# A change to a kernel

A Trainium2 kernel in Tile. Each change is traced through the code before it is run; then its result is given, and at the end why.

## The reference

~~~python
import numpy as np
def setup_inputs():
    B, S, D = 8, 2048, 2048
    return {
        "x": np.random.randn(B, S, D).astype(np.float32),
        "w": np.random.randn(D, D).astype(np.float32),
    }
def reference(x, w):
    cs = np.cumsum(x, axis=1)
    diff = cs - np.concatenate([np.zeros((cs.shape[0], 1, cs.shape[2]), dtype=np.float32), cs[:, :-1, :]], axis=1)
    return np.matmul(diff, w).astype(np.float32)
import numpy as _np_drawn
_drawn = setup_inputs
def setup_inputs():
    _np_drawn.random.seed(236103818)
    return _drawn()
~~~

## The kernel

This version passes the check below.

~~~python
from contextlib import ExitStack
import concourse.bass as bass
import concourse.tile as tile
from concourse import bass_isa, bass_utils, mybir
from concourse._compat import with_exitstack
from concourse.bass import ds, ts
@with_exitstack
def kernel_body(
    ctx: ExitStack,
    tc: tile.TileContext,
    x: bass.AP,
    w: bass.AP,
    out: bass.AP,
):
    nc = tc.nc
    P = 128
    B, S, D = x.shape
    M = B * S
    K = D
    N = D
    KO = K // P
    KH = KO // 2
    NH = N // 2
    NB = 512
    f16 = mybir.dt.float16
    bf16 = mybir.dt.bfloat16
    f32 = mybir.dt.float32
    ADD = mybir.AluOpType.add
    SUB = mybir.AluOpType.subtract
    MUL = mybir.AluOpType.mult
    MAX = mybir.AluOpType.max
    AX = mybir.AxisListType
    COPY = mybir.ActivationFunctionType.Copy
    ABS = mybir.ActivationFunctionType.Abs
    TOP = 2048.0
    ROW = 4000.0
    TINY = 1e-34
    EARLY = 3
    PLAIN = EARLY + 1
    KQ = KO // 4
    x2 = x.rearrange("b s d -> (b s) d")
    out2 = out.rearrange("b s d -> (b s) d")
    const = ctx.enter_context(tc.tile_pool(name="const", bufs=1))
    W = [const.tile([P, 4 * NH], f32, name=f"W{k}") for k in range(KH)]
    whole = [t.rearrange("p (a h n) -> p a h n", a=2, h=2) for t in W]
    pieces = [
        t.bitcast(f16).rearrange("p (i n j c) -> p i j n c", i=4, j=2, c=NB) for t in W
    ]
    B11, T1, B12, T2, B21, T3, B22, T4 = (
        [p[:, i // 2, i % 2] for p in pieces] for i in range(8)
    )
    wmax = const.tile([P, 2 * KO], f32, name="wmax")
    wred = const.tile([P, 1], f32, name="wred")
    uw = const.tile([P, 1], f32, name="uw")
    uinv = const.tile([P, 1], f32, name="uinv")
    fin = ctx.enter_context(tc.tile_pool(name="fin", bufs=2))
    small = ctx.enter_context(tc.tile_pool(name="small", bufs=6))
    xtpool = ctx.enter_context(tc.tile_pool(name="xT", bufs=2))
    psum = ctx.enter_context(tc.tile_pool(name="ps", bufs=1, space=bass.MemoryType.PSUM))
    def bank(i):
        return psum.tile([P, NB], f32, name=f"b{i}")
    def bring(t):
        xf = fin.tile([P, K], f32, name="fin")
        return xf, nc.sync.dma_start(xf, x2[ds(t * P, P), :])
    def measure(xf, waste):
        m = small.tile([P, 1], f32, name="m")
        return m, nc.scalar.activation(
            waste.bitcast(f16), xf, ABS, scale=1.0 / ROW, accum_out=m
        )
    def invert(m):
        s = small.tile([P, 1], f32, name="s")
        nc.vector.tensor_scalar(m, m, TINY, None, MAX)
        return s, nc.vector.reciprocal(s, m)
    def narrow(xf, s):
        xh = xf.bitcast(f16)[:, :K]
        return xh, nc.scalar.activation(xh, xf, COPY, scale=s)
    def place(t):
        if t % 2 == 0:
            return [xtpool.tile([P, KO, P], f16, name="xT")]
        return [xtpool.tile([P, KH, P], f16, name=f"xT{h}") for h in range(2)]
    def turn_over(xT, xh):
        n = K // len(xT)
        return [
            nc.sync.dma_start_transpose(a, xh[:, ds(i * n, n)])
            for i, a in enumerate(xT)
        ][-1]
    def prepare(t, waste, xf=None):
        if xf is None:
            xf, _ = bring(t)
        else:
            nc.sync.dma_start(xf, x2[ds(t * P, P), :])
        m, _ = measure(xf, waste)
        s, _ = invert(m)
        xh, _ = narrow(xf, s)
        xT = place(t)
        turn_over(xT, xh)
        return m, xT
    with tc.tile_pool(name="ring", bufs=7) as ring, tc.tile_pool(
        name="o", bufs=6
    ) as opool, tc.tile_pool(name="first", bufs=1) as first:
        eye = first.tile([P, P], bf16, name="eye")
        number = [first.tile([P, P], f32, name=f"number{i}") for i in range(3)]
        nc.vector.memset(number[0], 1.0)
        nc.vector.tensor_tensor_scan(
            number[1], number[0], number[0], 0.0, MUL, ADD
        )
        nc.vector.transpose(number[2], number[1])
        for i in range(0, P, 32):
            own = ds(i, 32)
            nc.vector.tensor_scalar(
                eye[own, :],
                number[1][own, :],
                number[2][own, i : i + 1],
                None,
                mybir.AluOpType.is_equal,
            )
        xP = first.tile([P, EARLY, KO, P], bf16, name="xP")
        def resting(q, r):
            return whole[KH - 1 - q][:, r // 2, 1, ds(r % 2 * NB, NB)]
        def load_x(q):
            for r in range(EARLY):
                nc.sync.dma_start(
                    resting(q, r), x2[ds(r * P, P), ds(q * KQ * P, KQ * P)]
                )
        def turn(t, xf, i):
            v = bank(6 + i % 2).bitcast(bf16)[:, :NB]
            xb = ring.tile([P, NB], bf16, name="xb", bufs=3)
            nc.vector.tensor_copy(xb, xf)
            for kk in range(KQ):
                at = ds(kk * P, P)
                nc.tensor.transpose(v[:, at], xb[:, at], eye)
            t = t.rearrange("p k m -> p (k m)")
            if i % 2 == 0:
                nc.scalar.copy(t, v)
            else:
                nc.vector.tensor_copy(t, v)
        def turn_x(q):
            for r in range(EARLY):
                turn(xP[:, r, ds(q * KQ, KQ), :], resting(q, r), q * EARLY + r)
        wb = {}
        def fetch(h, ko):
            wt = whole[ko % KH][:, ko // KH, h, :]
            nc.sync.dma_start(wt, w[ds(ko * P, P), ds(h * NH, NH)])
        def taken(h, ko):
            wt = whole[ko % KH][:, ko // KH, h, :]
            i = h * KO + ko
            b = wb[h, ko] = ring.tile([P, NH], bf16, name="wb")
            nc.scalar.copy(b, wt)
            engine = nc.vector
            engine.tensor_reduce(
                wmax[:, i : i + 1], wt, AX.X, MAX, apply_absolute_value=True
            )
        def plain(h, r, ko):
            for n in range(NH // NB):
                nc.tensor.matmul(
                    ps[r][n],
                    xP[:, r, ko, :],
                    wb[h, ko][:, ds(n * NB, NB)],
                    start=(ko == 0),
                    stop=(ko == KO - 1),
                )
        def put(c, rows, columns):
            nc.gpsimd.dma_start(out2[rows, columns], c)
        def plain_out(h, r):
            for n in range(2):
                if h == 0:
                    c = opool.tile([P, NB], f32, name="o")
                else:
                    c = ring.tile([P, NH], bf16, name="wb").bitcast(f32)
                if r % 2 == 0:
                    nc.scalar.copy(c, ps[r][n])
                else:
                    nc.vector.tensor_copy(c, ps[r][n])
                done.append((c, ds(r * P, P), ds(h * NH + n * NB, NB)))
        load_x(0)
        done = []
        for h in range(2):
            ps = [[bank(2 * r + n) for n in range(2)] for r in range(EARLY)]
            for ko in range(KO - KQ):
                if h == 0 and ko % KQ == 2:
                    load_x(ko // KQ + 1)
                fetch(h, ko)
                if h == 0 and ko % KQ == 0 and ko == 0:
                    turn_x(0)
                taken(h, ko)
                for r in range(EARLY):
                    plain(h, r, ko)
                if h == 0 and ko % KQ == 2:
                    turn_x(ko // KQ + 1)
            for ko in range(KO - KQ, KO):
                fetch(h, ko)
            if h == 1:
                late, _ = bring(EARLY)
            for ko in range(KO - KQ, KO):
                taken(h, ko)
            if h == 1:
                late_x = first.tile([P, KO, P], bf16, name="late")
                for q in range(4):
                    turn(late_x[:, ds(q * KQ, KQ), :], late[:, ds(q * NB, NB)], q)
                nc.vector.tensor_reduce(wred, wmax, AX.X, MAX)
                last = nc.gpsimd.partition_all_reduce(uw, wred, P, bass_isa.ReduceOp.max)
                nc.vector.tensor_scalar(uw, uw, TINY, 1.0 / TOP, MAX, MUL)
                nc.vector.reciprocal(uinv, uw)
                with tc.issue_after(last.ins):
                    for c, rows, columns in done:
                        put(c, rows, columns)
                done = []
            for r in range(EARLY):
                for ko in range(KO - KQ, KO):
                    plain(h, r, ko)
                plain_out(h, r)
        for c, rows, columns in done:
            put(c, rows, columns)
        def block(dst, a, h, k, engine):
            src = whole[k][:, a, h, :].rearrange("p (n c) -> p n c", c=NB)
            if engine is nc.vector:
                nc.vector.tensor_scalar(dst[k], src, uinv, None, MUL)
            else:
                nc.scalar.activation(dst[k], src, COPY, scale=uinv)
        def less(dst, p, q):
            for k in range(KH):
                nc.vector.tensor_tensor(dst[k], p[k], q[k], SUB)
        there = xP.rearrange("p r k m -> p (r k m)")
        waste = there[:, 2 * K :]
        got = {}
        got[PLAIN] = prepare(PLAIN, waste)
        for k in range(KH):
            block(B11, 0, 0, k, nc.vector if k % 2 else nc.scalar)
            block(B12, 0, 1, k, nc.vector)
        got[PLAIN + 1] = prepare(PLAIN + 1, waste, there[:, : 2 * K].bitcast(f32))
        for k in range(KH):
            block(B21, 1, 0, k, nc.vector)
        got[PLAIN + 2] = prepare(PLAIN + 2, waste)
        for k in range(KH):
            block(B22, 1, 1, k, nc.vector if k < 5 else nc.scalar)
        V, X = ([bank(i + n) for n in range(2)] for i in (6, 0))
        for a in range(2):
            for h in range(2):
                for k in range(KH):
                    for n in range(NH // NB):
                        nc.tensor.matmul(
                            (V, X)[h][n],
                            late_x[:, a * KH + k, :],
                            ((B11, B12), (B21, B22))[a][h][k][:, n, :],
                            start=(a == 0 and k == 0),
                            stop=(a == 1 and k == KH - 1),
                        )
        rows = ds(EARLY * P, P)
        for h in range(2):
            for n in range(2):
                c = opool.tile([P, NB], f32, name="o")
                nc.scalar.activation(c, (V, X)[h][n], COPY, scale=uw)
                put(c, rows, ds(h * NH + n * NB, NB))
        less(T1, B12, B11)
    class Part:
        def __init__(self, ap):
            self.all = ap
        def __getitem__(self, k):
            return self.all[:, k // 4, ds(k % 4 * P, P)]
        def half(self, n):
            return Quarter(self.all[:, n, :])
    class Quarter:
        def __init__(self, ap):
            self.all = ap
        def __getitem__(self, k):
            return self.all[:, ds(k * P, P)]
    S1, S2, S4g, S4h, S0 = (Part(B12[j]) for j in range(5))
    inpool = ctx.enter_context(tc.tile_pool(name="inner", bufs=1))
    inner = inpool.tile([P, 30, NB], f16, name="inner")
    spare = [inner[:, j, :] for j in range(30)]
    spare += [B12[k][:, n, :] for k in range(5, KH) for n in range(2)]
    def quarters(b):
        return *([spare.pop() for _ in range(4)] for _ in range(3)), *(
            [t[:, n, :] for t in b[4 * a : 4 * a + 4]] for a in range(2) for n in range(2)
        )
    in2, in3, in4 = quarters(B21), quarters(B22), quarters(T4)
    cpool = ctx.enter_context(tc.tile_pool(name="C", bufs=1))
    def product(ps, a, b, first):
        for k in range(KH):
            for n in range(NH // NB):
                nc.tensor.matmul(
                    ps[n],
                    a[k],
                    b[k][:, n, :],
                    start=(first and k == 0),
                    stop=(k == KH - 1),
                    skip_group_check=True,
                )
    def product_in(ps, a, b, first):
        for k in range(4):
            nc.tensor.matmul(
                ps, a[k], b[k], start=(first and k == 0), stop=(k == 3), skip_group_check=True
            )
    last = {}
    def after(engine, ask):
        if engine in last:
            with tc.issue_after(last[engine].ins):
                said = ask()
        else:
            said = ask()
        last[engine] = said[-1] if isinstance(said, tuple) else said
        return said
    def both(ps):
        return ps.unsqueeze(1).to_broadcast([P, 2, NB])
    def halves(c):
        return c.rearrange("p (n c) -> p n c", c=NB)
    def pieces_of(dst, ps):
        if isinstance(ps, list):
            return [(dst[:, ds(n * NB, NB)], ps[n]) for n in range(2)]
        return [(dst, ps)]
    def keep(dst, ps, scale):
        for c, p in pieces_of(dst, ps):
            after("act", lambda: nc.scalar.activation(c, p, COPY, scale=scale))
    def add(dst, ps, scale):
        for c, p in pieces_of(dst, ps):
            after(
                "dve", lambda: nc.vector.scalar_tensor_tensor(c, p, scale, c, MUL, ADD)
            )
    def put(c, t, h):
        after(
            "sp", lambda: nc.sync.dma_start(out2[ds(t * P, P), ds(h * NH, NH)], c)
        )
    def total(dst, p, q, op):
        after("dve", lambda: nc.vector.tensor_tensor(dst.all, p.all, q.all, op))
    def less(dst, p, q):
        for k in range(len(dst)):
            after("dve", lambda: nc.vector.tensor_tensor(dst[k], p[k], q[k], SUB))
    def less_in(Q1, Q2, Q4, t11, t12, t21, t22):
        less(Q1, t12, t11)
        less(Q2, t22, Q1)
        less(Q4, t21, Q2)
    def less_in3(Q1, Q2, Q4, t11, t12, t21, t22):
        less(t12, t22, t12)
    def new_c(slot):
        return cpool.tile([P, NH], f32, name=f"c{slot}")
    END = M // P
    came = {}
    units = {}
    def fetch_x(t):
        if t < END:
            came[t], _ = after("sp", lambda: bring(t))
    def weigh(t, slot):
        if t < END:
            xf = came.pop(t)
            m, _ = after("act", lambda: measure(xf, new_c(slot)))
            got[t] = m, None, xf
    def weigh_in(t, ps):
        if t < END:
            xf = came.pop(t)
            m = small.tile([P, 1], f32, name="m")
            m4 = small.tile([P, 4], f32, name="m4")
            for i in range(4):
                at = ds(i * NB, NB)
                after(
                    "act",
                    lambda: nc.scalar.activation(
                        ps[i % 2],
                        xf[:, at],
                        ABS,
                        scale=1.0 / ROW,
                        accum_out=m4[:, i : i + 1],
                    ),
                )
            after("dve", lambda: nc.vector.tensor_reduce(m, m4, AX.X, ADD))
            got[t] = m, None, xf
    def scale_of(t):
        if t < END:
            m, _, xf = got[t]
            s, _ = after("dve", lambda: invert(m))
            came[t] = xf, s
    def ready(t):
        if t < END:
            if t not in came:
                scale_of(t)
            xf, s = came[t]
            xh, _ = after("act", lambda: narrow(xf, s))
            came[t] = xh
    def turn(t):
        if t < END:
            xT, xh = place(t), came[t]
            got[t] = got[t][0], xT
            after("sp", lambda: turn_over(xT, xh))
    def unit(t):
        u = small.tile([P, 1], f32, name="u")
        after("dve", lambda: nc.vector.tensor_scalar(u, got[t][0], uw, None, MUL))
        return u
    def parts(t):
        xT = got[t][1]
        if len(xT) == 1:
            xT = xT[0][:, :KH, :], xT[0][:, KH:, :]
        return [Part(a.rearrange("p (n k) m -> p n (k m)", n=2)) for a in xT]
    def sums_in(a, b, first, second):
        a11, a12, a21, a22 = a.half(0), a.half(1), b.half(0), b.half(1)
        s1, s2, s3, s4 = (p.half(n) for p in (first, second) for n in range(2))
        def half_one():
            total(s1, a21, a22, ADD)
            total(s2, s1, a11, SUB)
        def half_two():
            total(s3, a11, a21, SUB)
            total(s4, a12, s2, SUB)
        return half_one, half_two, (a11, a12, a22, s1, s2, s3, s4)
    def inner_product(A, Q, banks, Cg, Ch, ug, uh, between=None):
        a11, a12, a22, s1, s2, s3, s4 = A
        Q1, Q2, Q4, t11, Q3, t21, t22 = Q
        q, e, y, z = banks
        product_in(q, a11, t11, True)
        add(Cg[:, :NB], q, ug)
        product_in(y, a12, t21, True)
        add(Cg[:, :NB], y, ug)
        if between:
            between(0)
        product_in(e, s1, Q1, True)
        product_in(q, s2, Q2, False)
        add(Cg[:, NB:], q, ug)
        if between:
            between(1)
        product_in(z, s4, t22, True)
        add(Cg[:, NB:], z, ug)
        add(Cg[:, NB:], e, ug)
        product_in(y, a22, Q4, True)
        add(Ch[:, :NB], y, uh)
        add(Ch[:, NB:], e, uh)
        if between:
            between(2)
        product_in(q, s3, Q3, False)
        add(halves(Ch), both(q), uh)
    def sums(t0, S4=None):
        A11, A12 = parts(t0)
        A21, A22 = parts(t0 + 1)
        total(S1, A21, A22, ADD)
        total(S2, S1, A11, SUB)
        total(A21, A11, A21, SUB)
        if S4:
            total(S4, A12, S2, SUB)
        return A21
    def group_plain(g, X, Y, Z, V, a, b, c, d):
        h = g + 2
        ug, uh = unit(g), unit(h)
        A11g, A12g = parts(g)
        A11h, A12h = parts(h)
        A21g, A22g = parts(g + 1)
        product(X, A11g, B11, True)
        C11g = new_c(a)
        keep(C11g, X, ug)
        product(V, A12g, B21, True)
        less(T2, B22, T1)
        less(T3[:2], B22[:2], B12[:2])
        total(S1, A21g, A22g, ADD)
        total(S2, S1, A11g, SUB)
        product(Y, A11h, B11, True)
        C11h = new_c(b)
        keep(C11h, Y, uh)
        weigh(h + 1, d)
        scale_of(h + 1)
        add(C11g, V, ug)
        total(A21g, A11g, A21g, SUB)
        put(C11g, g, 0)
        ready(h + 1)
        turn(h + 1)
        fetch_x(h + 4)
        less(T3[2:], B22[2:], B12[2:])
        product(Z, A12h, B21, True)
        add(C11h, Z, uh)
        put(C11h, h, 0)
        vg, vh = unit(g + 1), unit(h + 1)
        total(S4g, A12g, S2, SUB)
        less(T4, B21, T2)
        product(X, S2, T2, False)
        C12g = new_c(c)
        keep(C12g, X, ug)
        weigh(g + 4, d)
        scale_of(g + 4)
        product(Z, S1, T1, True)
        C22 = new_c(d)
        keep(C22, Z, vg)
        ready(g + 4)
        turn(g + 4)
        fetch_x(g + 5)
        product(X, A21g, T3, False)
        add(C22, X, vg)
        put(C22, g + 1, 1)
        A22h = parts(h + 1)[1]
        S3h = sums(h, S4h)
        product(Z, S4g, B22, False)
        add(C12g, Z, ug)
        put(C12g, g, 1)
        product(X, A22g, T4, False)
        C21 = new_c(b)
        keep(C21, X, vg)
        put(C21, g + 1, 0)
        weigh(h + 4, a)
        scale_of(h + 4)
        product(Y, S2, T2, False)
        C12h = new_c(a)
        keep(C12h, Y, uh)
        ready(h + 4)
        turn(h + 4)
        fetch_x(h + 5)
        less_in(*in2)
        less_in3(*in2)
        product(Z, S1, T1, True)
        C22 = new_c(d)
        keep(C22, Z, vh)
        weigh(g + 5, b)
        scale_of(g + 5)
        product(Y, S3h, T3, False)
        add(C22, Y, vh)
        put(C22, h + 1, 1)
        ready(g + 5)
        turn(g + 5)
        product(Z, S4h, B22, False)
        add(C12h, Z, uh)
        put(C12h, h, 1)
        fetch_x(g + 8)
        less_in(*in3)
        product(Y, A22h, T4, False)
        C21 = new_c(c)
        keep(C21, Y, vh)
        put(C21, h + 1, 0)
    def group(g, X, Y, Z, V, a, b, c, d):
        h = g + 2
        second = g == PLAIN + 4
        A11g, A12g = parts(g)
        A11h, A12h = parts(h)
        A21g, A22g = parts(g + 1)
        banks = V + Z
        q, e, y, z = banks
        if second:
            product(X, A11g, B11, True)
            units[g], units[h] = unit(g), unit(h)
        u = ug, uh = units.pop(g), units.pop(h)
        C11g = new_c(a)
        keep(C11g, X, ug)
        S3g = sums(g, S4g)
        if second:
            weigh(h + 1, c)
            ready(h + 1)
            less_in3(*in3)
            less_in(*in4)
            less_in3(*in4)
        turn(h + 1)
        fetch_x(h + 4)
        product(Y, A11h, B11, True)
        C11h = new_c(b)
        keep(C11h, Y, uh)
        weigh_in(g + 4, V)
        scale_of(g + 4)
        vg, vh = unit(g + 1), unit(h + 1)
        A21h, A22h = parts(h + 1)
        product(X, S2, T2, False)
        C12g = new_c(c)
        keep(C12g, X, ug)
        one, two, A2 = sums_in(A12g, A12h, S4h, S0)
        one()
        two()
        product(Z, S1, T1, True)
        C22 = new_c(d)
        keep(C22, Z, vg)
        add(C12g, Z, ug)
        total(S1, A21h, A22h, ADD)
        total(A21h, A11h, A21h, SUB)
        total(S2, S1, A11h, SUB)
        S3h = A21h
        product(X, S3g, T3, False)
        add(C22, X, vg)
        put(C22, g + 1, 1)
        ready(g + 4)
        def between_2(i):
            if i == 0:
                turn(g + 4)
            if i == 1:
                weigh(h + 4, d)
            if i == 2:
                put(C11g, g, 0)
                fetch_x(g + 5)
                ready(h + 4)
        inner_product(A2, in2, banks, C11g, C11h, *u, between_2)
        total(S4h, A12h, S2, SUB)
        turn(h + 4)
        put(C11h, h, 0)
        fetch_x(h + 5)
        one, two, A3 = sums_in(S4g, S4h, S0, S3g)
        one()
        two()
        product(Y, S2, T2, False)
        C12h = new_c(d)
        keep(C12h, Y, uh)
        product(Z, S1, T1, True)
        C22 = new_c(a)
        keep(C22, Z, vh)
        add(C12h, Z, uh)
        weigh(g + 5, b)
        one, two, A4 = sums_in(A22g, A22h, S1, S2)
        def between_3(i):
            if i == 2:
                put(C12g, g, 1)
                scale_of(g + 5)
                ready(g + 5)
        inner_product(A3, in3, banks, C12g, C12h, *u, between_3)
        put(C12h, h, 1)
        one()
        two()
        product(Y, S3h, T3, False)
        add(C22, Y, vh)
        put(C22, h + 1, 1)
        a11, a12, a22, s1, s2, s3, s4 = A4
        Q1, Q2, Q4, t11, Q3, t21, t22 = in4
        C21g, C21h = new_c(b), new_c(c)
        product_in(X[0], a12, t21, False)
        product_in(q, a11, t11, True)
        product_in(X[1], s4, t22, False)
        keep(C21g, X, vg)
        turn(g + 5)
        fetch_x(g + 8)
        add(C21g[:, :NB], q, vg)
        product_in(e, s1, Q1, True)
        add(C21g[:, NB:], e, vg)
        product_in(Y[0], a22, Q4, False)
        keep(C21h, Y, vh)
        product_in(q, s2, Q2, False)
        add(C21g[:, NB:], q, vg)
        put(C21g, g + 1, 0)
        weigh(h + 5, d)
        if g + 4 < END:
            product(X, parts(g + 4)[0], B11, True)
        add(C21h[:, NB:], e, vh)
        product_in(q, s3, Q3, False)
        scale_of(h + 5)
        for t in (g + 4, h + 4) if g + 4 < END else ():
            units[t] = unit(t)
        add(halves(C21h), both(q), vh)
        put(C21h, h + 1, 0)
        ready(h + 5)
    fetch_x(PLAIN + 3)
    fetch_x(PLAIN + 4)
    banks = [bank(i) for i in range(8)]
    banks = [banks[i : i + 2] for i in range(0, 8, 2)]
    slots = 0, 1, 2, 3
    for g in range(PLAIN, END, 4):
        (group_plain if g == PLAIN else group)(g, *banks, *slots)
        a, b, c, d = slots
        slots = (b, d, a, c) if g == PLAIN else (a, d, b, c)
_INS = ['x', 'w']
_OUTS = [((8, 2048, 2048), 'float32')]
def kernel(**inputs):
    import numpy as _np
    import concourse.bacc as _bacc
    import concourse.tile as _tile
    from concourse import mybir as _mybir
    from concourse.bass_utils import run_bass_kernel_spmd as _run
    nc = _bacc.Bacc("TRN2", target_bir_lowering=False, num_devices=1)
    arrays, args = {}, []
    for name in _INS:
        a = _np.ascontiguousarray(inputs[name])
        if a.dtype.kind in "iu":
            a = a.astype(_np.int64)
        arrays[f"in_{name}_dram"] = a
        args.append(nc.dram_tensor(f"in_{name}_dram", a.shape, _mybir.dt.from_np(a.dtype), kind="ExternalInput").ap())
    for i, (shape, dtype) in enumerate(_OUTS):
        dt = _mybir.dt.from_np(_np.dtype(dtype))
        args.append(nc.dram_tensor(f"out_{i}_dram", shape, dt, kind="ExternalOutput").ap())
    with _tile.TileContext(nc) as tc:
        kernel_body(tc, *args)
    r = _run(nc, [arrays], core_ids=[0])
    got = tuple(r.results[0][f"out_{i}_dram"] for i in range(len(_OUTS)))
    return got[0]
~~~

## The check

Each version is built for the chip and then run in the instruction-level simulator with its race detector on. The run must end, and the outputs must be finite and agree with the reference within bounds. A version can fail by a data race, a semaphore race, a deadlock, NaN or inf, wrong values, a read of memory that it has not written, or a refusal by the build. The simulator fills memory that was never written with NaN and refuses most reads of bytes that still belong to an earlier tile. Tile gives a tile its slot at its first write; tiles of one tag take their slots in the order in which the code first writes them, while other ready work may be reordered; a deadlock over slots is found when the kernel is built.

## Change 1, to the kernel above

~~~diff
--- before.py
+++ after.py
@@ -177,8 +177,9 @@
         for h in range(2):
             ps = [[bank(2 * r + n) for n in range(2)] for r in range(EARLY)]
             for ko in range(KO - KQ):
-                if h == 0 and ko % KQ == 2:
-                    load_x(ko // KQ + 1)
+                if h == 0 and ko == KQ:
+                    for q in range(1, 4):
+                        load_x(q)
                 fetch(h, ko)
                 if h == 0 and ko % KQ == 0 and ko == 0:
                     turn_x(0)
@@ -535,9 +536,7 @@
         if second:
             weigh(h + 1, c)
             ready(h + 1)
-            less_in3(*in3)
             less_in(*in4)
-            less_in3(*in4)
         turn(h + 1)
         fetch_x(h + 4)
         product(Y, A11h, B11, True)
@@ -575,6 +574,9 @@
                 fetch_x(g + 5)
                 ready(h + 4)
         inner_product(A2, in2, banks, C11g, C11h, *u, between_2)
+        if second:
+            less_in3(*in3)
+            less_in3(*in4)
         total(S4h, A12h, S2, SUB)
         turn(h + 4)
         put(C11h, h, 0)
@@ -596,41 +598,53 @@
                 put(C12g, g, 1)
                 scale_of(g + 5)
                 ready(g + 5)
-        inner_product(A3, in3, banks, C12g, C12h, *u, between_3)
-        put(C12h, h, 1)
-        one()
-        two()
-        product(Y, S3h, T3, False)
-        add(C22, Y, vh)
-        put(C22, h + 1, 1)
-        a11, a12, a22, s1, s2, s3, s4 = A4
-        Q1, Q2, Q4, t11, Q3, t21, t22 = in4
-        C21g, C21h = new_c(b), new_c(c)
-        product_in(X[0], a12, t21, False)
-        product_in(q, a11, t11, True)
-        product_in(X[1], s4, t22, False)
-        keep(C21g, X, vg)
-        turn(g + 5)
-        fetch_x(g + 8)
-        add(C21g[:, :NB], q, vg)
-        product_in(e, s1, Q1, True)
-        add(C21g[:, NB:], e, vg)
-        product_in(Y[0], a22, Q4, False)
-        keep(C21h, Y, vh)
-        product_in(q, s2, Q2, False)
-        add(C21g[:, NB:], q, vg)
-        put(C21g, g + 1, 0)
-        weigh(h + 5, d)
+        def seven():
+            product(Y, S3h, T3, False)
+            add(C22, Y, vh)
+            put(C22, h + 1, 1)
+        def four():
+            a11, a12, a22, s1, s2, s3, s4 = A4
+            Q1, Q2, Q4, t11, Q3, t21, t22 = in4
+            C21g, C21h = new_c(b), new_c(c)
+            product_in(X[0], a12, t21, False)
+            product_in(q, a11, t11, True)
+            product_in(X[1], s4, t22, False)
+            keep(C21g, X, vg)
+            turn(g + 5)
+            fetch_x(g + 8)
+            add(C21g[:, :NB], q, vg)
+            product_in(e, s1, Q1, True)
+            add(C21g[:, NB:], e, vg)
+            product_in(Y[0], a22, Q4, False)
+            keep(C21h, Y, vh)
+            product_in(q, s2, Q2, False)
+            add(C21g[:, NB:], q, vg)
+            put(C21g, g + 1, 0)
+            weigh(h + 5, d)
+            if g + 4 < END:
+                product(X, parts(g + 4)[0], B11, True)
+            add(C21h[:, NB:], e, vh)
+            product_in(q, s3, Q3, False)
+            scale_of(h + 5)
+            for t in (g + 4, h + 4) if g + 4 < END else ():
+                units[t] = unit(t)
+            add(halves(C21h), both(q), vh)
+            put(C21h, h + 1, 0)
+            ready(h + 5)
         if g + 4 < END:
-            product(X, parts(g + 4)[0], B11, True)
-        add(C21h[:, NB:], e, vh)
-        product_in(q, s3, Q3, False)
-        scale_of(h + 5)
-        for t in (g + 4, h + 4) if g + 4 < END else ():
-            units[t] = unit(t)
-        add(halves(C21h), both(q), vh)
-        put(C21h, h + 1, 0)
-        ready(h + 5)
+            inner_product(A3, in3, banks, C12g, C12h, *u, between_3)
+            put(C12h, h, 1)
+            one()
+            two()
+            seven()
+            four()
+        else:
+            one()
+            two()
+            seven()
+            four()
+            inner_product(A3, in3, Z + V, C12g, C12h, *u, between_3)
+            put(C12h, h, 1)
     fetch_x(PLAIN + 3)
     fetch_x(PLAIN + 4)
     banks = [bank(i) for i in range(8)]
~~~

### Trace

1. The diff, hunk by hunk.
   - Hunk 1: `load_x(1..3)` moves from `ko` = 2, 6, 10 to `ko == KQ`. It touches the resting places in W6, W5 and W4, and the SP queue.
   - Hunk 2: `less_in3(*in3)` and `less_in3(*in4)` leave their place after `ready(h + 1)`.
   - Hunk 3: both calls come back after `inner_product(A2, ...)`, still under `second`. They touch the n=1 halves of B22[0:4] and T4[0:4].
   - Hunk 4: the tail of `group` becomes `seven()` and `four()`. When `g + 4 >= END`, `one`, `two`, `seven` and `four` run before `inner_product(A3, ...)`, whose banks become `Z + V`. It touches tags c0 to c3 of `cpool` (bufs=1), the PSUM banks, and S0, S1, S2, S3g.

2. Hunk 1, the constants. D = 2048, so KO = 16, KH = 8, KQ = 4. The first loop runs `ko` = 0..11. `load_x(0)` before the loops writes `whole[7][:, r // 2, 1, ...]`, so W7.
   `resting(1, r)` lies in `whole[6]`, `resting(2, r)` in `whole[5]`, `resting(3, r)` in `whole[4]`, always in the h=1 half. Each piece is 512 columns, and r = 0, 1, 2 go to a = 0, 0, 1.

3. Hunk 1, the trips with h = 0.
   - ko=0: `fetch(0, 0)` writes W0, `turn_x(0)` reads W7, which `load_x(0)` wrote. Closed.
   - ko=1: `fetch(0, 1)` writes W1.
   - ko=2: the old code called `load_x(1)` at the top of this trip. The new condition `ko == KQ` is false. `fetch(0, 2)` writes W2. At the end of the trip `if h == 0 and ko % KQ == 2: turn_x(ko // KQ + 1)` is unchanged and calls `turn_x(1)`.
   - ko=4: `load_x(1)`, `load_x(2)` and `load_x(3)` are issued.
   - ko=6: `turn_x(2)`, loaded at ko=4. Closed.
   - ko=10: `turn_x(3)`, loaded at ko=4. Closed.

4. Question: does anything write W6's h=1 half before `turn_x(1)` at ko=2? The fetches so far touched W0, W1 and W2. `fetch(0, 6)` comes four trips later, and writes only the h=0 half. `load_x(0)` touched W7 alone. So `nc.vector.tensor_copy(xb, xf)` with `xf = resting(1, 0)` reads W6 before any instruction has written any byte of it.
   Dependencies follow the order of the code. The later `load_x(1)` is therefore a write after this read, and cannot be its source. W6 gets its slot at its first write, and the code has no write of W6 before this read. The read is of memory never written, on every schedule.

5. What the value would do if let through: NaN in `xb`, through the transposes with `eye` into `xP[:, r, 4:8, :]`, then into the matmuls of ko = 4..7 and the first 384 output rows. That is the consequence; the unwritten read is the cause and comes earlier.

6. Hunk 1, the other direction: does loading earlier overwrite anything? W5 and W4 h=1 halves are next written by `fetch(1, ko)` in the h=1 pass, after `turn_x(2)` and `turn_x(3)`. Nothing is lost there.

7. Hunks 2 and 3. `less_in` reads t12 in `less(Q1, t12, t11)`, and `less_in3` replaces it by t22 - t12, so it must run after `less_in` of the same set.
   `less_in(*in3)` ran in `group_plain`, `less_in(*in4)` runs in the second group before both `less_in3` calls. Q1, Q2 and Q4 are therefore built from the original t12.
   The first reader of the in3 Q3 is `product_in(q, s3, Q3, False)` within `inner_product(A3, ...)`, after the new place. The in4 Q3 is read in `four()`, later again. `inner_product(A2, in2, ...)` reads neither. Closed. Operands are f16 in SBUF on VectorE, start partition 0 for all, so no quadrant difference arises.

8. Hunk 4, ordinary groups. For `g + 4 < END` the calls are A3, `put(C12h, h, 1)`, `one`, `two`, `seven`, `four`, in the old order. The closures read `q, e`, `X`, `Y`, `C22`, `vg`, `vh` after their last assignments; `C22` is the second one, in slot a, at the call. `C21g`, `C21h` are local to `four`, and nothing outside uses them. Closed.

9. Hunk 4, the last group. END = 16384 / 128 = 128, `g` = 4, 8, ..., 124. At g = 124, `g + 4 < END` is false and the else branch runs. Slots there:
   - slot c: `C12g = new_c(c)`, kept from X, then added to; its last accesses are in A3 and `put(C12g, g, 1)` in `between_3(2)`.
   - slot b: C11h, put before; C21g follows. Fine.
   - slot d: first C22, put; then C12h, live until after A3.
   - slot a: C11g, put; then the second C22, put in `seven`.
   `four()` does `C21g, C21h = new_c(b), new_c(c)`, and `keep(C21h, Y, vh)` is the first write of C21h under tag c{c}, with bufs=1.

10. Question: can C12g release slot c before that write? In this branch `inner_product(A3, in3, Z + V, C12g, ...)` is written after `four()`. The adds into C12g pass through `after("dve", ...)`, and queue behind `add(C21h[:, NB:], e, vh)`, which needs C21h. C21h waits for the release of C12g, which waits for adds that stand behind C21h's add. That is a cycle over a slot, certain, and found by the build when it schedules the last group.

11. The rest of that branch. A3 uses S0 and S3g, while `one` and `two` for A4 write S1 and S2, whose readers `product(Y, S2, T2, ...)` and `product(Z, S1, T1, ...)` come earlier. Tile orders these. With `Z + V`, q = Z[0] and e = Z[1]. `product_in(q, a11, t11, True)` starts the bank afresh, and `product_in(q, s2, Q2, False)` adds to it as in the usual form. No further fault is needed.

12. Weighing. Two faults are certain: the read of W6 at ko=2 by `turn_x(1)`, and the slot cycle on c{c} at g = 124.
   The read stands near the start of the kernel, so a build that examines it meets it before it reaches the last group. If the builder lets such a read pass, the deadlock is reported instead, before the simulator could see NaN. The printed lines do not settle how the builder treats such a read. The earlier instruction makes an unwritten read the leading forecast, with the deadlock as the close second.

Verdict before the run: it reads memory that it has not written, or goes out of bounds (chance of passing: 1 in 100).

### Result

The version deadlocked.

~~~text
DeadlockException: Deadlock detected!
Tile c2_11664 (needed by I-11689, InstActivation from kernel.py::314) is waiting for a slot of tag 'c2' (without tag= or offset=, a tile's tag is its name) of pool 'C' (bufs=1); all of that tag's slots are held by c2_11507.
If the tiles on a line above must be live at the same time, raise bufs= for their tag or give some of them another tag.
  line 676, in kernel: with _tile.TileContext(nc) as tc:
~~~

## Trying a fix

Step 10: `c2_11664` is `C21h` at g = 124 (c = 2), `I-11689` its first `keep`, and `c2_11507` is `C12g`. Tag c1 (a) is free after `put(C22, h + 1, 1)`. Step 4's unwritten read is mended too: loads come at ko = 2.

~~~diff
--- before.py
+++ after.py
@@ -178,5 +178,5 @@
             ps = [[bank(2 * r + n) for n in range(2)] for r in range(EARLY)]
             for ko in range(KO - KQ):
-                if h == 0 and ko == KQ:
+                if h == 0 and ko == 2:
                     for q in range(1, 4):
                         load_x(q)
@@ -606,5 +606,5 @@
             a11, a12, a22, s1, s2, s3, s4 = A4
             Q1, Q2, Q4, t11, Q3, t21, t22 = in4
-            C21g, C21h = new_c(b), new_c(c)
+            C21g, C21h = new_c(b), new_c(c if g + 4 < END else a)
             product_in(X[0], a12, t21, False)
             product_in(q, a11, t11, True)
~~~

In the last group `C12g`, `C12h`, `C21g` and `C21h` then hold slots c, d, b and a, four tiles in four slots. `C22` leaves slot a in `seven()`, whose add and put wait for nothing in A3. All resting pieces are written before `turn_x(1)`, and the fetches before that touch only W0 to W2. No space is added. The remaining risk is the reordered A3 on `Z + V`, where every bank starts afresh. Chance of passing: 92 in 100.

The patched version passed the check.

The run confirms that the two edits together pass, simulated and not on a chip. The slot edit cures the deadlock and keeps A3 last. The load edit gives up `ko == KQ` for ko = 2; no run tested it alone, and no run reported the unwritten read. Loading q = 1 alone at ko = 2 would have let q = 2 and 3 stay at `KQ`, ahead of `turn_x(2)` and `turn_x(3)`; no run tested that form.

## Why change 1 failed

The deciding rule is that a second tile of a `bufs=1` tag needs the first one's last use to finish, so that use must not be forced behind anything that needs the second tile. It comes from the pool's declaration, the `after` chain and the check's text. Before the change, A3 and its puts stood ahead of `new_c(c)`, so the slot could be freed.

On a chip. The build stops while the instructions are being ordered, so no program exists and nothing reaches a chip.

The trace in hindsight. Step 12 went wrong. Step 10 had the reported cycle in full, yet step 12 ranked the read of W6 first because "The read stands near the start of the kernel". Position in the kernel was taken for order of detection. The check's text says that a deadlock over slots is found when the kernel is built, and attributes the handling of never-written memory to the simulator, which runs only on a built kernel. Step 12 itself noted that the deadlock would be reported "instead" if the builder let the read pass, but left it second.

Steps 3 and 4 hold as a reading of the code: `turn_x(1)` at ko = 2 precedes `load_x(1)` at ko = 4. The build stopped on the deadlock, so what that read would have reported was not seen. The patched version does not have this fault, since the loads come at the top of trip 2 and `turn_x(1)` at its end. The slot lists of step 9 recount correctly.

To carry over. When a reordering moves the last uses of a tile past the first write of another tile of the same bufs=1 tag, check whether forced engine order puts those uses behind the new tile's. When such a cycle stands beside an unwritten read, rank them by the stage that detects each, not by place in the kernel.
